# A change to a kernel

A Trainium2 kernel in Tile for eight cores. Each change is traced through the code before it is run; then its result is given, and at the end why.

## The inputs

From the reference program:

~~~python
D_MODEL = 1024
BATCH = 1
SEQ = 512
DEPTH = 1
HEAD_DIM = 64
NSA_HEADS = D_MODEL // 2 // HEAD_DIM
NSA_KV_GROUPS = 2
CMP_BLOCK = 32
CMP_STRIDE = 16
CMP_HIDDEN = 256
SEL_BLOCK = 64
SEL_TOPN = 16
NSA_WINDOW = 512
SWA_HEADS = D_MODEL // 2 // HEAD_DIM
SWA_KV_HEADS = 2
SWA_WINDOW = 128
REL_BUCKETS = 32
REL_MAX_DIST = 128
MEM_LEN = 256
XATTN_HEADS = 4
XATTN_HEAD_DIM = D_MODEL // XATTN_HEADS
D_FF = ((8 * D_MODEL // 3 + 127) // 128) * 128
NSA_WIDTH = NSA_HEADS * HEAD_DIM
NSA_KV_WIDTH = NSA_KV_GROUPS * HEAD_DIM
SWA_WIDTH = SWA_HEADS * HEAD_DIM
SWA_KV_WIDTH = SWA_KV_HEADS * HEAD_DIM
IN_WIDTH = NSA_WIDTH + 6 * NSA_KV_WIDTH + 3 * NSA_HEADS + SWA_WIDTH + 2 * SWA_KV_WIDTH + 2 * D_MODEL
Q_BLOCK = 128
EPS = 1e-6
NEG_INF = -1e30
FORCE = 1e4
kernel_name = 'hybrid_nsa_swa_sink_macaron_layer'
~~~

The reference program's inputs, by name, type and shape, before any split over the cores:

~~~text
x: bfloat16 [1, 512, 1024]
mem: bfloat16 [1, 256, 1024]
norm_ffn1: bfloat16 [1, 1024]
w1_gate: bfloat16 [1, 1024, 2816]
w1_up: bfloat16 [1, 1024, 2816]
w1_down: bfloat16 [1, 2816, 1024]
norm_mix: bfloat16 [1, 1024]
w_in: bfloat16 [1, 1024, 4120]
cmp_pe_k: bfloat16 [1, 32, 64]
cmp_w1_k: bfloat16 [1, 2048, 256]
cmp_w2_k: bfloat16 [1, 256, 64]
cmp_pe_v: bfloat16 [1, 32, 64]
cmp_w1_v: bfloat16 [1, 2048, 256]
cmp_w2_v: bfloat16 [1, 256, 64]
attn_sinks: bfloat16 [1, 8]
rel_bias: bfloat16 [32, 16]
w_up_a: bfloat16 [1, 512, 1024]
w_up_b: bfloat16 [1, 512, 1024]
w_out: bfloat16 [1, 1024, 1024]
norm_xattn: bfloat16 [1, 1024]
norm_mem: bfloat16 [1, 1024]
w_xq: bfloat16 [1, 1024, 1024]
w_xkv: bfloat16 [1, 1024, 2048]
w_xo: bfloat16 [1, 1024, 1024]
norm_ffn2: bfloat16 [1, 1024]
w2_gate: bfloat16 [1, 1024, 2816]
w2_up: bfloat16 [1, 1024, 2816]
w2_down: bfloat16 [1, 2816, 1024]
norm_final: bfloat16 [1024]
~~~

## The kernel

This version passes the check below. Parts that the changes do not touch are left out, as marked.

~~~python
import math
from contextlib import ExitStack
import numpy as np
import ml_dtypes
import concourse.bass as bass
from concourse import mybir
BF = mybir.dt.bfloat16
F32 = mybir.dt.float32
H = mybir.dt.float16
ACT = mybir.ActivationFunctionType
ALU = mybir.AluOpType
AX = mybir.AxisListType
GROUPS = [list(range(8))]
ALL = ("core_a", "core_b", "hbm")
D = 1024
# ... lines 16 to 32 left out
def _bucket(d):
    d = np.maximum(d, 0)
    dm = np.maximum(d, 1).astype(np.float32)
    large = 16 + (np.log(dm / np.float32(16)) / np.float32(math.log(8.0)) * 16).astype(np.int32)
    large = np.minimum(large, 31)
    return np.where(d < 16, d, large)
def _tables():
# ... lines 40 to 49 left out
    sel = np.zeros((128, 3, 2, 4), np.float32)
    for h in range(4):
        sel[rows // 32 == h, :, :, h] = 1.0
    cv = np.zeros((8, 128, 2), np.float32)
    for c in range(8):
        for half in range(2):
            tok = 8 * (half * 32 + rows % 32) + c
            cv[c, :, half] = tok >= 31
    rep = np.zeros((128, 2, 128), np.float32)
    for half in range(2):
        rep[half * 32 + rows % 32, half, rows] = 1.0
    cst = np.concatenate([np.eye(128), np.kron(np.eye(4), np.eye(32)[::-1]), rep.reshape(128, 256), sel.reshape(128, 24)], axis=1)
    return one.reshape(8, 33, 2 * TABW).astype(bf), cst.astype(bf), cv.astype(bf)
def kernel(tc, ins, outs, dbg=None):
    nc = tc.nc
    V, A, PE, G, SP = nc.vector, nc.scalar, nc.tensor, nc.gpsimd, nc.sync
# ... lines 66 to 72 left out
    with ExitStack() as es:
        es.enter_context(tc.manual_schedule())
        sb = es.enter_context(tc.sbuf_pool(name="sb", bufs=1))
        wk = es.enter_context(tc.sbuf_pool(name="wk", bufs=2))
        dr = es.enter_context(tc.tile_pool(name="dr", bufs=1, space=bass.MemoryType.DRAM))
        pp = es.enter_context(tc.psum_pool(name="pp", bufs=6))
        pt = es.enter_context(tc.psum_pool(name="pt", bufs=2))
        def S(name, shape, dt=BF, tag=None, bufs=1):
            return sb.tile(shape, dt, name=name, tag=tag or name, bufs=bufs)
        def PS(shape, dt=F32):
            return pp.tile(shape, dt, name="ps", tag="ps")
        def PT(shape, dt=BF):
            return pt.tile(shape, dt, name="pst", tag="pst")
        def preload(f):
            A.preload_act_table(f)
# ... lines 88 to 94 left out
        A.dma_start(out=rows1[:], in_=ins["norm_ffn1"][0].rearrange("(k p) -> k p", p=128))
        A.dma_start(out=cst[:, 0:128], in_=cst_d[:, 0:128])
        ident, idrev, rep, sel = cst[:, 0:128], cst[:, 128:256], cst[0:64, 256:512], cst[:, 512:536]
# ... lines 98 to 113 left out
        preload(ACT.Sqrt)
# ... lines 115 to 130 left out
        xo_own = S("xown", [32, 2, D])
# ... lines 132 to 134 left out
        cval = S("cval", [128, 2])
        SP.dma_start(out=cval[:], in_=cv_d[bass.ds(pid, 1), :, :].squeeze(0))
# ... lines 137 to 140 left out
        wAB = S("wAB", [128, 8, 1280], tag="r1")
        wC = S("wC", [128, 8, 792])
        wkv = S("wkv", [128, 8, 2, 128])
        SP.dma_start(out=wAB[:, :, 512:1280], in_=win[:, :, 512:1280])
        SP.dma_start(out=wC[:, :, 536:792], in_=win[:, :, 1816:2072])
# ... lines 146 to 157 left out
        idh = S("idh", [128, 128], H)
# ... lines 159 to 162 left out
        sinkf = S("sinkf", [128, 2], F32)
        nsink = S("nsink", [128, 2], F32)
        kcS = S("kcS", [128, 2, 2, 64], H)
        def warm(n):
            ps = PT([128, 512], F32)
            for _ in range(n):
# ... lines 169 to 172 left out
        for _ in range(8):
# ... lines 174 to 176 left out
        def sumsq(tiles, ss, t0):
            for t, xx in enumerate(tiles):
                junk = S(f"jk{nf[0]}{t0}{t}", [128, D], tag=f"jk{t % 2}")
                if t % 2 == 0:
                    A.activation(junk[:], xx, ACT.Square, accum_out=ss[:, t0 + t:t0 + t + 1])
                else:
                    V.scalar_tensor_tensor(junk[:], xx, 1.0, xx, ALU.mult, ALU.mult, accum_out=ss[:, t0 + t:t0 + t + 1])
        def rdiag(ss, n, nt):
            rt = S(f"rt{n}", [128, nt], F32)
            A.activation(rt[:], ss[:], ACT.Sqrt, bias=epst[:], scale=1.0 / D)
            rr = S(f"rr{n}", [128, nt], F32)
            V.reciprocal(rr[:], rt[:])
            dg = [wk.tile([128, 128], H, name=f"dg{t}", tag=f"dg{t}", bufs=1) for t in range(nt)]
            for t in range(nt):
                V.tensor_scalar(dg[t][:], ident, rr[:, t:t + 1], None, ALU.mult)
# ... lines 192 to 199 left out
        def xpose(a):
            for t in range(2):
                pv, pa = PS([128, NV, 128], BF), PS([128, 8 - NV, 128], BF)
# ... lines 203 to 205 left out
                V.tensor_tensor(hv[:, 0:NV], pv[:].rearrange("p k (q r) -> p k q r", r=4),
                                g1F[:, 0:NV].unsqueeze(2).unsqueeze(3).to_broadcast([128, NV, 32, 4]), ALU.mult)
                for ft in range(NV, 8):
                    A.activation(hv[:, ft], pa[:, ft - NV, :].rearrange("p (q r) -> p q r", r=4), ACT.Copy, scale=g1F[:, ft:ft + 1])
        sizes = [128, 128, 96]
        act = [None, None]
        def gate_up(wg, wu, mov, ms, hooks=()):
            pg = {m: PS([128, 2, 256]) for m in ms}
            for k in range(8):
                if k >= 2 and k - 2 < len(hooks):
                    hooks[k - 2]()
                for m in ms:
                    for j, wt in enumerate((wg, wu)):
                        PE.matmul(pg[m][:sizes[m], j, :], wt[:, k, 128 * m:128 * m + sizes[m]], mov(k),
                                  start=(k == 0 and j == 0), stop=(k == 7), skip_group_check=True)
            return pg
        def silu(a, pg, ms, rb=None):
            zts, sgs = {}, {}
            for m in ms:
                z = sizes[m]
                sgs[m] = wk.tile([128, 256], H, name="sg", tag="sg", bufs=3)
                gate = pg[m][:z, 0, :]
                if rb is not None:
                    zts[m] = wk.tile([128, 2, 256], H, name="zt", tag="zt", bufs=3)
                    V.tensor_tensor(zts[m][:z], pg[m][:z], rb[:z].unsqueeze(1).to_broadcast([z, 2, 256]), ALU.mult)
                    gate = zts[m][:z, 0, :]
                A.activation(sgs[m][:z], gate, ACT.Silu)
            for m in ms:
                z = sizes[m]
                up = pg[m][:z, 1, :] if rb is None else zts[m][:z, 1, :]
                V.scalar_tensor_tensor(act[a][:z, m, :], up, 0.5 / FS, sgs[m][:z], ALU.mult, ALU.mult)
        def down_mm(a, wd, fts):
            pss = [PS([128, 2, 256]) for _ in range(len(fts) // 2)]
            for ks in ((0, 1), (2,)):
                for n, ft in enumerate(fts):
                    for kk in ks:
                        PE.matmul(pss[n // 2][:, n % 2, :], wd[:sizes[kk], kk, 128 * ft:128 * ft + 128], act[a][:sizes[kk], kk, :],
                                  start=(kk == 0 and n % 2 == 0), stop=(kk == 2), skip_group_check=True)
            return pss
        def down_out(part, pss, fts):
            for n, ps in enumerate(pss):
                dst = part[:, :, fts[2 * n]:fts[2 * n] + 2, :].rearrange("p s f i -> p f s i")
                src = ps[:].rearrange("p f (s i) -> p f s i", s=8)
                if n % 2 == 0:
                    A.copy(dst, src)
                else:
                    V.tensor_copy(dst, src)
        def a2a(cc, recv, part, n):
            return cc.remote_dma_broadcast_einops(recv, part[:].rearrange("p s f i -> p s (f i)"),
                                                  remote_sem=cc.sems[n], rearrange="R p S f -> S p R f")
        def new_act(i):
            for a in range(2):
                act[a] = S(f"act{i}{a}", [128, 3, 256], H, tag=f"act{a}")
            return [S(f"part{i}_{a}", [128, 8, 8, 32], H, tag=f"part{a}") for a in range(2)]
        class norm:
            def __init__(self, n, xs, Wd):
                self.Wd = Wd
                gc = gcol(n)
                sq = wk.tile([128, 8, Wd], BF, name="sq", tag="sq", bufs=1)
                self.xg = wk.tile([128, 8, Wd], F32, name="xg", tag="xg", bufs=1)
                self.sq = sq
                for p in range(2):
                    A.activation(sq[:, 4 * p:4 * p + 4, :], xs[p], ACT.Square)
                for p in (1, 0):
                    sl = slice(4 * p, 4 * p + 4)
                    V.tensor_tensor(self.xg[:, sl, :], xs[p], gc[:, sl].unsqueeze(2).to_broadcast([128, 4, Wd]), ALU.mult)
            def mm(self):
                self.ps = PS([128, self.Wd])
                for k in range(8):
                    PE.matmul(self.ps[:], ones[:], self.sq[:, k, :], start=(k == 0), stop=(k == 7))
            def post(self, nxt, dsts):
                rt = wk.tile([128, self.Wd], F32, name="frt", tag="frt")
                A.activation(rt[:], self.ps[:], ACT.Sqrt, bias=epst[:], scale=1.0 / D)
                if nxt is not None:
                    preload(nxt)
                rr = wk.tile([128, self.Wd], F32, name="frr", tag="frr")
                V.reciprocal(rr[:], rt[:])
                for dst, fs, ts in dsts:
                    nf_, nt_ = fs.stop - fs.start, ts.stop - ts.start
                    V.tensor_tensor(dst, self.xg[:, fs, ts], rr[:, ts].unsqueeze(1).to_broadcast([128, nf_, nt_]), ALU.mult)
        def halves(t):
            return [t[:, 0:4, :], t[:, 4:8, :]]
        def rsum(recv, first=None):
            out = []
            for p in range(2):
                ps = PS([128, 4, 32])
                if first is not None:
                    for f4 in range(4):
                        ft = 4 * p + f4
                        PE.matmul(ps[:, f4, :], first[:, 128 * ft:128 * ft + 128], ident[0:32, 0:32],
                                  start=(f4 == 0), stop=False, skip_group_check=True)
                out.append(ps)
            for p in range(2):
                for r in range(8):
                    PE.matmul(out[p][:].rearrange("p f i -> p (f i)"), id32[:], recv[:, r, 128 * p:128 * p + 128],
                              start=(first is None and r == 0), stop=(r == 7), skip_group_check=True)
# ... lines 302 to 309 left out
        def mid_consts():
            gps = PT([128, 44])
            PE.transpose(gps[:], rows[:], ident[0:44, 0:44])
            V.tensor_copy(idh[:], ident)
            V.tensor_scalar(id32[:], ident, FS, None, ALU.mult)
            V.tensor_copy(gT[:], gps[:])
            V.tensor_copy(gF[:], gps[:, 0:40])
            V.tensor_copy(kcS[:, :, :, 62], gT[:, 40:44].rearrange("p (j m) -> p j m", j=2))
            V.memset(kcS[:, :, :, 63], 0.0)
            V.tensor_copy(sinkf[:], sink_bf[:])
            V.tensor_copy(relp[:].rearrange("p (w h g) -> p w h g", w=2, h=4), relaug[:].rearrange("p (w g h) -> p w h g", w=2, g=2))
            V.tensor_scalar(nsink[:], sinkf[:], -1.0, None, ALU.mult)
# ... lines 322 to 335 left out
        rrb = S("rrb", [128, 2, 256], F32, tag="kmg")
        def stats(a):
            sumsq([xa[a][:, t, :] for t in range(2)], ss0, 2 * a)
        def stats0():
            stats(1)
            dgs.extend(rdiag(ss0, 0, 4))
            preload(ACT.Silu)
        def spread0():
            psr = PT([128, 4, 128], F32)
            for t in range(4):
                PE.matmul(psr[:, t, :], onesh[:], dgs[t][:], start=True, stop=True, skip_group_check=True)
# ... lines 347 to 357 left out
        ka = S("ka", [128, 2, 8, 160], H)
        va = S("va", [128, 4, 384], H)
        h2 = S("h2", [128, 2, 8, 32], H, tag="hh", bufs=2)
        x1 = S("x1", [128, 8, 64], F32, tag="xr", bufs=2)
        kmg = S("kmg", [128, 8, 128], H)
        cols = [(wAB, 512), (wAB, 640), (wAB, 768), (wAB, 1024), (wC, 536)]
        big = S("big", [128, 7168], H, tag="w2")
        hB = big[:, 0:4096].rearrange("p (a r f) -> p a r f", a=2, r=8)
        cB = big[:, 4096:6144].rearrange("p (r f) -> p r f", r=8)
        gall = big[:, 6144:7168].rearrange("p (r f) -> p r f", r=8)
        if True:
            es_c = ExitStack()
            cc = es_c.enter_context(tc.collective(replica_groups=GROUPS, shared_outs=[rvt[:], ka[:], va[:], big[:]], sems=10))
            inc = [None] * 10
# ... lines 372 to 374 left out
            inc[0] = a2a(cc, rvt[:, 0], part[0], 0)
            cc.wait_inc(cc.sems[0], inc[0], acquire=[rvt[:, 0]])
            fence(rvt[0:1, 0, 7, 0:8])
            for j in range(2):
                SP.dma_start(out=wkv[:, :, j, :],
# ... lines 380 to 385 left out
            bias_load()
            SP.dma_start(out=wC[:, 0:4, 0:536], in_=win[:, 0:4, 1280:1816])
            preload(ACT.Sqrt)
            def kvproj(a):
                psk = PS([128, 5, 32])
                for j, (wt, c0) in enumerate(cols):
                    for k in range(8):
                        PE.matmul(psk[:, j, :], wt[:, k, c0:c0 + 128], h2[:, a, k, :], start=(k == 0), stop=(k == 7))
                kown = wk.tile([128, 160], H, name="kown", tag="kown")
                V.tensor_copy(kown[:], psk[:].rearrange("p j i -> p (j i)"))
                inc[2 + 2 * a] = cc.remote_dma_broadcast_einops(ka[:, a], kown[:], remote_sem=cc.sems[2 + 2 * a], repeat="R p f -> S p R f")
                psv = PS([32, 384])
                for j, (wt, c0) in enumerate([(wAB, 896), (wAB, 1152), (wC, 664)]):
                    for k in range(8):
                        PE.matmul(psv[:, 128 * j:128 * j + 128], h2[:, a, k, :], wt[:, k, c0:c0 + 128], start=(k == 0), stop=(k == 7))
                vown = wk.tile([32, 384], H, name="vown", tag="vown")
                A.copy(vown[:], psv[:])
                inc[3 + 2 * a] = cc.remote_dma_broadcast_einops(va[:, 2 * a:2 * a + 2, :], vown[:], remote_sem=cc.sems[3 + 2 * a],
                                                                repeat="R (a i) c -> S (i R) a c", sizes={"i": 16, "a": 2})
            def h2dst(a):
                return [(h2[:, a, 4 * p:4 * p + 4, :], slice(4 * p, 4 * p + 4), slice(0, 32)) for p in range(2)]
            ps1 = rsum(rvt[:, 0], xo_own[:, 0, :])
            n0 = norm(1, [ps1[0][:], ps1[1][:]], 32)
            for p in range(2):
                V.tensor_copy(x1[:, 4 * p:4 * p + 4, 0:32], ps1[p][:])
            pss = down_mm(1, w1d, (0, 1, 2, 3))
            down_out(part[1], pss, (0, 1, 2, 3))
            n0.mm()
            n0.post(None, h2dst(0))
            pss = down_mm(1, w1d, (4, 5, 6, 7))
            down_out(part[1], pss, (4, 5, 6, 7))
            inc[1] = a2a(cc, rvt[:, 1], part[1], 1)
            cc.wait_inc(cc.sems[1], inc[1], acquire=[rvt[:, 1]])
            kvproj(0)
            dg3 = rdiag(ss3, 3, 2)
            memT = S("memT", [128, 8, 256], H)
            for ft in range(8):
                ps = PS([128, 256])
                for t in range(2):
                    PE.matmul(ps[:, 128 * t:128 * t + 128], memt[t][:, 128 * ft:128 * ft + 128], dg3[t][:], start=True, stop=True)
                if ft % 2:
                    A.activation(memT[:, ft, :], ps[:], ACT.Copy, scale=gcol(3)[:, ft:ft + 1])
                else:
                    V.tensor_scalar(memT[:, ft, :], ps[:], gcol(3)[:, ft:ft + 1], None, ALU.mult)
            fence(rvt[0:1, 1, 7, 0:8])
            SP.dma_start(out=wC[:, 4:8, 0:536], in_=win[:, 4:8, 1280:1816])
            for hh in range(2):
# ... lines 433 to 459 stand in the diff
            psq = PS([128, 4, 64])
            for m in range(4):
                for g in range(2):
                    for k in range(8):
# ... lines 464 to 478 stand in the diff
            SP.dma_start(out=cw2[:, j], in_=W[f"cmp_w2_{k}"].rearrange("(m p) n -> p m n", p=128))
        fence(ka[0:1, 1, 7, 0:8])
        wGs = S("wGs", [128, 8, 2, 128])
        for j in range(2):
            SP.dma_start(out=wGs[:, :, j, :],
                         in_=W["w_in"][:, 2072 + D * j:2072 + D * j + D].rearrange("(k p) (c n) -> c p k n", p=128, c=8)[bass.ds(pid, 1)].squeeze(0))
        late = []
        def pace(dst, src, probe):
            SP.dma_start(out=dst, in_=src)
            late.append(probe)
            if len(late) >= 2:
                fence(late[-2])
        wup = S("wup", [128, 2, 4, D], tag="r1")
        for j, k in ((1, "w_up_b"), (0, "w_up_a")):
            for hh in range(2):
                pace(wup[:, j, 2 * hh:2 * hh + 2], fmaj(k)[:, 2 * hh:2 * hh + 2], wup[0:1, j, 2 * hh:2 * hh + 1, 0:8])
        wout = S("wout", [128, 8, D], tag="w1")
        wxq = S("wxq", [128, 8, D])
        wxo = S("wxo", [128, 8, D])
        for wt, k in ((wout, "w_out"), (wxq, "w_xq"), (wxo, "w_xo")):
            for hh in range(2):
                pace(wt[:, 4 * hh:4 * hh + 4, :], fmaj(k)[:, 4 * hh:4 * hh + 4, :], wt[0:1, 4 * hh:4 * hh + 1, 0:8])
        w2g, w2u, w2d = ffn_w(2, "w2")
        for hh in range(2):
            gu_load(2, w2g, w2u, hh)
        down_load(2, w2d)
        def lin(wt, kk, src, order=None):
            out = [PS([128, 4, 64]) for _ in range(2)]
            for k0 in range(0, kk, 4):
                for m in range(8):
                    for k in range(k0, k0 + 4):
                        PE.matmul(out[m // 4][:, m % 4, :], wt[:, k, 128 * m:128 * m + 128], src[:, k, :],
                                  start=(k == 0 and m % 4 == 0), stop=(k == kk - 1), skip_group_check=True)
            return out
        oTa = S("oTa", [128, 4, 64], H)
        oTb = S("oTb", [128, 4, 64], H)
        kcT = S("kcT", [128, 31], H)
        vc = S("vc", [31, 2, 64], H)
        NMT = S("nmt", [128, 4, 4], F32)
        DEN = S("dent", [128, 4, 4], F32)
        SCT = S("sct", [128, 4, 4], F32)
        def kview(g, j, k0, k1):
            for h in range(2):
                i0, i1 = max(k0 // 8, 32 * h) - 32 * h, min(k1 // 8, 32 * h + 32) - 32 * h
                if i0 < i1:
                    yield 256 * h + 8 * i0 - k0, 8 * (i1 - i0), ka[64 * g:64 * g + 64, h, :, 32 * j + i0:32 * j + i1].rearrange("p r i -> p i r")
        def stage1(u):
            br, half, g = u
            hg = 2 * half + g
            q, kj, k0 = (qb, 4, KB0[half]) if br == 3 else (qa, 1 + br, 0)
            n = NK[half] - k0
            ps = PS([128, 512])
            PE.matmul(ps[:, :n], idrev, bias[br == 3][g][:, 512 - n:512], start=True, stop=False, skip_group_check=True)
            for o, w, kv in kview(g, kj, k0, NK[half]):
                PE.matmul(ps[:, o:o + w], q[64 * g:64 * g + 64, half].rearrange("p m i -> p (m i)"), kv, start=False, stop=True,
                          skip_group_check=True)
            nm = NMT[:, hg, br:br + 1]
            V.tensor_reduce(nm, ps[:, :n], AX.X, ALU.max, negate=True)
            if br == 3:
                V.tensor_tensor(nm, nm, nsink[:, g:g + 1], ALU.min)
            P = wk.tile([128, 512], H, name="P", tag="P", bufs=3)
            A.activation(P[:, :n], ps[:, :n], ACT.Exp, bias=nm, accum_out=DEN[:, hg, br:br + 1])
            return P, n
        def stage2(u, P, n):
            nb = (n + 127) // 128
            w = min(n, 128)
            tp = PT([128, 4, 128], H)
            for b in range(nb):
                PE.transpose(tp[:w, b, :], P[:, 128 * b:128 * b + w], idh[:])
            pT = wk.tile([128, 4, 128], H, name="pT", tag="pT", bufs=3)
            if u[0] == 3:
                A.copy(pT[:w, :nb, :], tp[:w, :nb, :])
            else:
                V.tensor_copy(pT[:w, :nb, :], tp[:w, :nb, :])
            return pT, nb
        def stage3(u, pT, nb, oo):
            br, half, g = u
            for b in range(nb):
                if br == 0:
                    n = 15 if half == 0 else 31
                    PE.matmul(oo, pT[:n, b, :], vc[:n, g, :], start=True, stop=True, skip_group_check=True)
                else:
                    kb, c0 = {1: (0, 0), 2: (0, 128), 3: (KB0[half] // 128, 256)}[br]
                    PE.matmul(oo, pT[:, b, :], va[:, kb + b, c0 + 64 * g:c0 + 64 * g + 64], start=(b == 0), stop=(b == nb - 1),
                              skip_group_check=True)
        def finish(o16, half, g, oT):
# ... lines 565 to 666 stand in the diff
                PE.matmul(psc[64 * g:64 * g + 64, :], cw2[:, 0, ht, :], hid[:, ht, g, :], start=(ht == 0), stop=(ht == 1))
        V.tensor_scalar(kcT[:], psc[:], 0.5, None, ALU.mult)
        psw = PS([31, 2, 64])
        for g in range(2):
# ... lines 671 to 688 stand in the diff
            b0 = 512 - NK[half] + 31
            for g in range(2):
                PE.matmul(psC[g][:, half, :n], idrev, bias[0][g][:, b0:b0 + 16 * (n - 1) + 1:16], start=True, stop=False, skip_group_check=True)
                PE.matmul(psC[g][:, half, :n], qa[64 * g:64 * g + 64, half].rearrange("p m i -> p (m i)"), kcT[64 * g:64 * g + 64, :n],
                          start=False, stop=True, skip_group_check=True)
        PC = wk.tile([128, 4, 32], H, name="PC", tag="PC", bufs=1)
        for half in range(2):
            n = 15 if half == 0 else 31
            for g in range(2):
# ... lines 698 to 704 stand in the diff
            n = 15 if half == 0 else 31
# ... lines 706 to 740 stand in the diff
            sl = slice(4 * p, 4 * p + 4)
            V.scalar_tensor_tensor(mg[0][:, sl, :], gall[:, sl, 0:64], 1.0, psa[p][:], ALU.add, ALU.mult)
            V.tensor_tensor(mrg[:, sl, :], mg[0][:, sl, :], mg[1][:, sl, :], ALU.add)
        ps = lin(wout, 8, mrg)
        x2 = S("x2", [128, 8, 64], F32, tag="xr", bufs=2)
        for p in range(2):
            sl = slice(4 * p, 4 * p + 4)
            V.scalar_tensor_tensor(x2[:, sl, :], ps[p][:], 0.5, x1[:, sl, :], ALU.mult, ALU.add)
        def normed(n, xx, nxt, dsts):
            nn = norm(n, halves(xx), 64)
            warm(3)
            nn.mm()
            warm(4)
            nn.post(nxt, dsts)
        h3 = S("h3", [128, 8, 64], H, tag="hh", bufs=2)
        normed(2, x2, ACT.Exp, [(h3[:, 4 * p:4 * p + 4, :], slice(4 * p, 4 * p + 4), slice(0, 64)) for p in range(2)])
        ps = lin(wxq, 8, h3)
        qx = S("qx", [128, 8, 64], H, tag="mg0")
        V.tensor_scalar(qx[:, 0:4, :], ps[0][:], 1.0 / 16, None, ALU.mult)
        A.activation(qx[:, 4:8, :], ps[1][:], ACT.Copy, scale=1.0 / 16)
        pss = PS([128, 2, 256])
        for hd in range(4):
            for k in range(2):
                PE.matmul(pss[64 * (hd % 2):64 * (hd % 2) + 64, hd // 2, :], qx[:, 2 * hd + k, :], mkv[:, 2 * hd + k, 0:256],
                          start=(k == 0), stop=(k == 1))
        xm = S("xm", [128, 2], F32)
        xden = S("xden", [128, 2], F32)
        xr = S("xrcp", [128, 2], F32)
        px = S("px", [128, 2, 256], H, tag="mg1")
        tp = PT([128, 2, 2, 128], H)
        for j in range(2):
            V.tensor_reduce(xm[:, j:j + 1], pss[:, j, :], AX.X, ALU.max, negate=True)
            A.activation(px[:, j, :], pss[:, j, :], ACT.Exp, bias=xm[:, j:j + 1], accum_out=xden[:, j:j + 1])
        preload(ACT.Sqrt)
        for j in range(2):
            V.reciprocal(xr[:, j:j + 1], xden[:, j:j + 1])
            V.tensor_scalar(px[:, j, :], px[:, j, :], xr[:, j:j + 1], None, ALU.mult)
            for t in range(2):
                PE.transpose(tp[:, j, t, :], px[:, j, 128 * t:128 * t + 128], idh[:])
        pxT = S("pxT", [128, 2, 2, 128], H, tag="mrg")
        V.tensor_copy(pxT[:, 0], tp[:, 0])
        A.copy(pxT[:, 1], tp[:, 1])
        pso = PS([128, 8, 64])
        for hd in range(4):
            for dt in range(2):
                for t in range(2):
                    PE.matmul(pso[:, 2 * hd + dt, :], mkv[:, 2 * hd + dt, 256 + 128 * t:256 + 128 * t + 128],
                              pxT[:, hd // 2, t, 64 * (hd % 2):64 * (hd % 2) + 64], start=(t == 0), stop=(t == 1))
        ox = S("ox", [128, 8, 64], H, tag="kvo")
        V.tensor_copy(ox[:, 0:4, :], pso[:, 0:4, :])
        A.copy(ox[:, 4:8, :], pso[:, 4:8, :])
        ps = lin(wxo, 8, ox)
        x3 = S("x3", [128, 8, 64], F32, tag="xr", bufs=2)
        for p in range(2):
            sl = slice(4 * p, 4 * p + 4)
            V.tensor_tensor(x3[:, sl, :], ps[p][:], x2[:, sl, :], ALU.add)
        h4 = S("h4", [128, 2, 8, 32], H, tag="hh", bufs=2)
        normed(4, x3, ACT.Silu, [(h4[:, a], slice(0, 8), slice(32 * a, 32 * a + 32)) for a in range(2)])
        hA = S("hA", [128, 2, 8, 256], H, tag="rv")
        with tc.collective(replica_groups=GROUPS, shared_outs=[hA[:]], sems=2) as cc:
            incs = [cc.remote_dma_broadcast_einops(hA[:, p], h4[:, p].rearrange("p f i -> p (f i)"),
                                                   remote_sem=cc.sems[p], repeat="R p f -> S p R f") for p in range(2)]
            for p in range(2):
                cc.wait_inc(cc.sems[p], incs[p], acquire=[hA[:, p]])
# ... lines 805 to 808 left out
        x4 = S("x4", [128, 8, 64], F32, tag="xr", bufs=2)
# ... lines 810 to 817 left out
        with tc.collective(replica_groups=GROUPS, shared_outs=[rv2[:], ya[0][:], ya[1][:]], sems=4) as cc:
            def tail1(a):
                ps = rsum(rv2[:, a])
                for p in range(2):
                    V.tensor_tensor(x4[:, 4 * p:4 * p + 4, 32 * a:32 * a + 32], ps[p][:], x3[:, 4 * p:4 * p + 4, 32 * a:32 * a + 32], ALU.add)
# ... lines 823 to 825 left out
            def tail3(a):
# ... lines 827 to 830 left out
                A.copy(yt[a][:, 512:1024], yps[:, 512:1024])
                iy = cc.remote_dma_broadcast_einops(ya[a][:], yt[a][:], remote_sem=cc.sems[2 + a], repeat="R p f -> S p R f")
                cc.wait_inc(cc.sems[2 + a], iy, acquire=[ya[a][:]])
            def store(a):
                for q in range(2):
                    (SP, A)[q].dma_start(out=ov[a, :, 4 * q:4 * q + 4, :], in_=ya[a][:, 4 * q:4 * q + 4, :])
# ... lines 837 to 839 left out
            ii = a2a(cc, rv2[:, 0], part[0], 0)
            cc.wait_inc(cc.sems[0], ii, acquire=[rv2[:, 0]])
# ... lines 842 to 844 left out
            preload(ACT.Sqrt)
# ... lines 846 to 852 left out
            ii = a2a(cc, rv2[:, 1], part[1], 1)
            cc.wait_inc(cc.sems[1], ii, acquire=[rv2[:, 1]])
# ... lines 855 to 862 left out
        if dbg:
            for nme, t in dict(x1=x1, ka=ka, va=va, qa=qa, oTa=oTa, oTb=oTb, x2=x2, x3=x3, x4=x4, mkv=mkv,
                               kcT=kcT, vc=vc, gates=gates, ox=ox).items():
                dbg(nme, t)
~~~

## The check

Each version is built for the chip and then run in the instruction-level simulator with its race detector on. The run must end, and the outputs must be finite and agree with the reference within bounds. A version can fail by a data race, a semaphore race, a deadlock, NaN or inf, wrong values, a read of memory that it has not written, or a refusal by the build. The simulator fills memory that was never written with NaN and refuses most reads of bytes that still belong to an earlier tile. Tile gives a tile its slot at its first write; tiles of one tag take their slots in the order in which the code first writes them, while other ready work may be reordered; a deadlock over slots is found when the kernel is built.

## Change 1, to the kernel above

~~~diff
--- before.py
+++ after.py
@@ -433,27 +433,20 @@
                 SP.dma_start(out=wAB[:, 4 * hh:4 * hh + 4, 0:512], in_=win[:, 4 * hh:4 * hh + 4, 0:512])
             ps1 = rsum(rvt[:, 1], xo_own[:, 1, :])
             n1 = norm(1, [ps1[0][:], ps1[1][:]], 32)
-            kvo = S("kvo", [128, 512], H)
-            psm = PS([128, 256])
-            for k in range(8):
-                PE.matmul(psm[:], wkv[:, k, 0, :], memT[:, k, :], start=(k == 0), stop=(k == 7))
             n1.mm()
             n1.post(ACT.Exp, h2dst(1))
             for p in range(2):
                 A.copy(x1[:, 4 * p:4 * p + 4, 32:64], ps1[p][:])
-            A.copy(kvo[:, 0:256], psm[:])
-            psm2 = PS([128, 2, 128])
-            for t in range(2):
-                for k in range(8):
-                    PE.matmul(psm2[:, t, :], memT[:, k, 128 * t:128 * t + 128], wkv[:, k, 1, :], start=(k == 0), stop=(k == 7))
-            A.copy(kvo[:, 256:512], psm2[:].rearrange("p t n -> p (t n)"))
+            for a in (0,):
+                cc.wait_inc(cc.sems[2 + 2 * a], inc[2 + 2 * a], acquire=[ka[:, a]])
+                cc.wait_inc(cc.sems[3 + 2 * a], inc[3 + 2 * a], acquire=[va[:, 2 * a:2 * a + 2, :]])
+            V.tensor_copy(kmg[:].rearrange("p r (j i) -> p r j i", j=2)[:, :, :, 0:32], ka[:, 0, :, 0:64].rearrange("p r (j i) -> p r j i", j=2))
             kvproj(1)
             for a in range(2):
                 inc[6 + a] = cc.remote_dma_broadcast_einops(hB[:, a], h2[:, a].rearrange("p f i -> p (f i)"), remote_sem=cc.sems[6 + a],
                                                             repeat="R p f -> S p R f")
-                cc.wait_inc(cc.sems[2 + 2 * a], inc[2 + 2 * a], acquire=[ka[:, a]])
-                cc.wait_inc(cc.sems[3 + 2 * a], inc[3 + 2 * a], acquire=[va[:, 2 * a:2 * a + 2, :]])
-        V.tensor_copy(kmg[:].rearrange("p r (j i) -> p r j i", j=2)[:, :, :, 0:32], ka[:, 0, :, 0:64].rearrange("p r (j i) -> p r j i", j=2))
+            cc.wait_inc(cc.sems[4], inc[4], acquire=[ka[:, 1]])
+            cc.wait_inc(cc.sems[5], inc[5], acquire=[va[:, 2:4, :]])
         qa = S("qa", [128, 2, 4, 32], H)
         qb = S("qb", [128, 2, 4, 32], H)
         def qproj(q, wt, c0):
@@ -464,15 +457,7 @@
                         PE.matmul(psq[64 * g:64 * g + 64, m, :], wt[:, k, c0 + 256 * g + 64 * m:c0 + 256 * g + 64 * m + 64], h2[:, :, k, :],
                                   start=(k == 0), stop=(k == 7))
             V.tensor_scalar(q[:], psq[:].rearrange("p m (a i) -> p a m i", a=2), 0.125, None, ALU.mult)
-        qproj(qb, wC, 24)
-        psg = PS([64, 24])
-        for a in range(2):
-            for k in range(8):
-                PE.matmul(psg[32 * a:32 * a + 32], h2[:, a, k, :], wC[:, k, 0:24], start=(k == 0), stop=(k == 7))
-        gth = S("gth", [64, 24], H)
-        A.activation(gth[:], psg[:], ACT.Tanh, scale=0.5)
-        qproj(qa, wAB, 0)
-        cw1 = S("cw1", [128, 2, 2, 256], tag="memT")
+        cw1 = S("cw1", [128, 2, 2, 256], tag="xa1")
         cw2 = S("cw2", [128, 2, 2, 64])
         for j, k in enumerate("kv"):
             SP.dma_start(out=cw1[:, j], in_=W[f"cmp_w1_{k}"].rearrange("(m p) n -> p m n", p=128))
@@ -565,102 +550,107 @@
             for par in range(2):
                 PE.matmul(oT[64 * par:64 * par + 64, 2 * g:2 * g + 2, 32 * half:32 * half + 32], o16[:],
                           idh[:].rearrange("p (a b i) -> p b a i", a=2, b=2)[:, par], start=True, stop=True, skip_group_check=True)
-        ooB = PS([128, 4, 64])
-        ooA = [PS([128, 2, 3, 64]) for _ in range(2)]
+        oo = [PS([128, 8, 64]) for _ in range(2)]
         pipe = []
-        def push(u, done):
-            pipe.append([u, done, stage1(u)])
-            if len(pipe) >= 2:
-                e = pipe[-2]
-                e[2] = stage2(e[0], *e[2])
-            if len(pipe) >= 3:
-                e = pipe[-3]
-                e[1](e[0], *e[2])
+        def push(u):
+            pipe.append([u, stage1(u)])
+            n = len(pipe)
+            if n >= 3:
+                pipe[n - 3].append(stage2(pipe[n - 3][0], *pipe[n - 3][1]))
+            if n >= 4:
+                out(pipe[n - 4])
+        def out(e):
+            br, half, g = e[0]
+            stage3(e[0], *e[2], oo[half][:, 2 * br + g, :])
         def flush():
-            e = pipe[-1]
-            e[2] = stage2(e[0], *e[2])
-            for e in pipe[-2:]:
-                e[1](e[0], *e[2])
-            pipe.clear()
-        def doneB(u, pT, nb):
-            br, half, g = u
-            stage3(u, pT, nb, ooB[:, 2 * half + g, :])
-        def doneA(u, pT, nb):
-            br, half, g = u
-            stage3(u, pT, nb, ooA[half][:, g, br, :])
-        push((3, 0, 0), doneB)
-        push((3, 0, 1), doneB)
-        push((1, 0, 0), doneA)
-        push((1, 0, 1), doneA)
+            n = len(pipe)
+            for k in range(3):
+                e = pipe[n - 3 + k]
+                if len(e) < 3:
+                    e.append(stage2(e[0], *e[1]))
+                out(e)
+        def seg(half, br, g):
+            return oo[half][:, 2 * br + g, :]
+        qproj(qb, wC, 24)
+        push((3, 0, 0))
+        push((3, 0, 1))
+        qproj(qa, wAB, 0)
+        psg = PS([64, 24])
+        for a in range(2):
+            for k in range(8):
+                PE.matmul(psg[32 * a:32 * a + 32], h2[:, a, k, :], wC[:, k, 0:24], start=(k == 0), stop=(k == 7))
+        gth = S("gth", [64, 24], H)
+        A.activation(gth[:], psg[:], ACT.Tanh, scale=0.5)
+        push((1, 0, 0))
         V.tensor_copy(kmg[:].rearrange("p r (j i) -> p r j i", j=2)[:, :, :, 32:64], ka[:, 1, :, 0:64].rearrange("p r (j i) -> p r j i", j=2))
         for j in range(2):
             for g in range(2):
                 for p in range(2):
                     G.tensor_copy(kcS[64 * p:64 * p + 64, j, :, 31 * g:31 * g + 31],
                                   kmg[64 * g:64 * g + 64, bass.ds((pidg % 2) * 4 + p, 2, 2), bass.ds(pidg // 2 + 64 * j, 31, 2)])
+        push((1, 0, 1))
+        gt = PS([128, 2, 24])
+        for half in range(2):
+            PE.matmul(gt[:, half, :], rep[:, 128 * half:128 * half + 128], gth[:], start=True, stop=True)
+        push((2, 0, 0))
+        gsel = S("gsel", [128, 2, 24], F32)
+        for half in range(2):
+            V.scalar_tensor_tensor(gsel[:, half, :], gt[:, half, :], 1.0, sel, ALU.add, ALU.mult)
+        graw = S("graw", [128, 2, 6], F32)
+        V.tensor_reduce(graw[:], gsel[:].rearrange("p a (b h) -> p a b h", h=4), AX.X, ALU.add)
+        push((2, 0, 1))
+        gates = S("gates", [128, 2, 3, 2], F32)
+        V.tensor_scalar(gates[:], graw[:].rearrange("p a (b g) -> p a b g", g=2), 0.5, None, ALU.mult)
+        for half in range(2):
+            V.tensor_scalar(gates[:, half, 0, :], gates[:, half, 0, :], cval[:, half:half + 1], None, ALU.mult)
         cpart = S("cpart", [128, 4, 64], H)
         gsh = S("gsh", [128, 8, 128], H, tag="part0")
         mkv = S("mkv", [128, 8, 512], H, tag="hT")
-        if True:
-            push((2, 0, 0), doneA)
-            push((2, 0, 1), doneA)
-            push((3, 1, 0), doneB)
-            psp = PS([128, 4, 64])
-            for j in range(2):
-                for ht in range(2):
-                    for m in range(2):
-                        PE.matmul(psp[:, 2 * j + ht, :], cw1[:, j, m, 128 * ht:128 * ht + 128], kcS[:, j, m, :], start=(m == 0), stop=(m == 1))
-            V.tensor_copy(cpart[:], psp[:])
-            inc[8] = cc.remote_dma_broadcast_einops(cB, cpart[:].rearrange("p a n -> p (a n)"), remote_sem=cc.sems[8], repeat="R p f -> S p R f")
-            cc.wait_inc(cc.sems[8], inc[8], acquire=[cB])
-            for a in range(2):
-                cc.wait_inc(cc.sems[6 + a], inc[6 + a], acquire=[hB[:, a]])
-            push((3, 1, 1), doneB)
-            push((1, 1, 0), doneA)
-            push((1, 1, 1), doneA)
-            es_in = S("es_in", [128, 2, 2], F32)
-            V.tensor_tensor(es_in[:], NMT[:, :, 3].rearrange("p (a g) -> p a g", a=2), sinkf[:].unsqueeze(1).to_broadcast([128, 2, 2]), ALU.add)
-            es_o = S("es_o", [128, 4], F32)
-            A.activation(es_o[:], es_in[:].rearrange("p a g -> p (a g)"), ACT.Exp)
-            V.tensor_tensor(SCT[:, :, 3], DEN[:, :, 3], es_o[:], ALU.add)
-            V.reciprocal(SCT[:, :, 3], SCT[:, :, 3])
-            o16s = [wk.tile([128, 64], H, name="o16", tag="o16", bufs=4) for _ in range(4)]
-            for hg in range(4):
-                V.tensor_scalar(o16s[hg][:], ooB[:, hg, :], SCT[:, hg, 3:4], None, ALU.mult)
-            oTBp = PS([128, 4, 64])
-            for half in range(2):
-                for g in range(2):
-                    finish(o16s[2 * half + g], half, g, oTBp)
-            V.tensor_copy(oTb[:], oTBp[:])
-            psh = PS([128, 4, 64])
-            for r in range(8):
-                PE.matmul(psh[:].rearrange("p a n -> p (a n)"), idh[:], cB[:, r, :], start=(r == 0), stop=(r == 7))
-            pbias = S("pbias", [128, 4], F32)
-            V.tensor_copy(pbias[:], psh[:, :, 62])
-            hx = S("hx", [128, 4, 62], F32, tag="jk0")
-            V.tensor_tensor(hx[:], psh[:, :, 0:62], pbias[:].unsqueeze(2).to_broadcast([128, 4, 62]), ALU.add)
-            hu = S("hu", [128, 4, 62], F32, tag="jk1")
-            V.tensor_tensor(hu[:], hx[:], hx[:], ALU.mult)
-            V.tensor_scalar(hu[:], hu[:], 0.044715, 1.0, ALU.mult, ALU.add)
-            V.tensor_tensor(hu[:], hu[:], hx[:], ALU.mult)
-            hth = S("hth", [128, 4, 62], F32, tag="xown")
-            A.activation(hth[:], hu[:], ACT.Tanh, scale=math.sqrt(2.0 / math.pi))
-            def gate_half(j):
-                psx = PS([128, 2, 8, 32])
-                for k in range(8):
-                    PE.matmul(psx[:], wGs[:, k, j, :], hB[:, :, :, 32 * k:32 * k + 32], start=(k == 0), stop=(k == 7))
-                A.activation(gsh[:, :, 64 * j:64 * j + 64].rearrange("p r (a i) -> p a r i", a=2), psx[:], ACT.Tanh, scale=0.5)
-            gate_half(1)
+        psp = PS([128, 4, 64])
+        for j in range(2):
+            for ht in range(2):
+                for m in range(2):
+                    PE.matmul(psp[:, 2 * j + ht, :], cw1[:, j, m, 128 * ht:128 * ht + 128], kcS[:, j, m, :], start=(m == 0), stop=(m == 1))
+        V.tensor_copy(cpart[:], psp[:])
+        inc[8] = cc.remote_dma_broadcast_einops(cB, cpart[:].rearrange("p a n -> p (a n)"), remote_sem=cc.sems[8], repeat="R p f -> S p R f")
+        push((3, 1, 0))
+        push((3, 1, 1))
+        kvo = S("kvo", [128, 512], H)
+        psm = PS([128, 2, 256])
+        for k in range(8):
+            PE.matmul(psm[:, 0, :], wkv[:, k, 0, :], memT[:, k, :], start=(k == 0), stop=(k == 7))
+        push((1, 1, 0))
+        for t in range(2):
+            for k in range(8):
+                PE.matmul(psm[:, 1, 128 * t:128 * t + 128], memT[:, k, 128 * t:128 * t + 128], wkv[:, k, 1, :], start=(k == 0), stop=(k == 7))
+        A.copy(kvo[:], psm[:].rearrange("p a n -> p (a n)"))
+        cc.wait_inc(cc.sems[8], inc[8], acquire=[cB])
+        for a in range(2):
+            cc.wait_inc(cc.sems[6 + a], inc[6 + a], acquire=[hB[:, a]])
+        psh = PS([128, 4, 64])
+        for r in range(8):
+            PE.matmul(psh[:].rearrange("p a n -> p (a n)"), idh[:], cB[:, r, :], start=(r == 0), stop=(r == 7))
+        push((1, 1, 1))
+        pbias = S("pbias", [128, 4], F32)
+        V.tensor_copy(pbias[:], psh[:, :, 62])
+        hx = S("hx", [128, 4, 62], F32, tag="jk0")
+        V.tensor_tensor(hx[:], psh[:, :, 0:62], pbias[:].unsqueeze(2).to_broadcast([128, 4, 62]), ALU.add)
+        hu = S("hu", [128, 4, 62], F32, tag="jk1")
+        V.tensor_tensor(hu[:], hx[:], hx[:], ALU.mult)
+        V.tensor_scalar(hu[:], hu[:], 0.044715, 1.0, ALU.mult, ALU.add)
+        V.tensor_tensor(hu[:], hu[:], hx[:], ALU.mult)
+        hth = S("hth", [128, 4, 62], F32, tag="xown")
+        A.activation(hth[:], hu[:], ACT.Tanh, scale=math.sqrt(2.0 / math.pi))
         hid = S("hid", [128, 4, 2, 31], H)
         V.scalar_tensor_tensor(hid[:].rearrange("p a g n -> p (a g n)"), hth[:].rearrange("p a n -> p (a n)"), 1.0,
                                hx[:].rearrange("p a n -> p (a n)"), ALU.add, ALU.mult)
-        gate_half(0)
-        inc[9] = cc.remote_dma_broadcast_einops(gall, gsh[:], remote_sem=cc.sems[9], rearrange="R p S f -> S p R f")
-        cc.wait_inc(cc.sems[9], inc[9], acquire=[gall])
-        es_c.close()
-        with tc.collective(replica_groups=GROUPS, shared_outs=[mkv[:]], sems=1) as cc:
-            i2 = cc.remote_dma_broadcast_einops(mkv[:], kvo[:], remote_sem=cc.sems[0], repeat="R p f -> S p R f")
-            cc.wait_inc(cc.sems[0], i2, acquire=[mkv[:]])
+        def gate_half(j):
+            psx = PS([128, 2, 8, 32])
+            for k in range(8):
+                PE.matmul(psx[:], wGs[:, k, j, :], hB[:, :, :, 32 * k:32 * k + 32], start=(k == 0), stop=(k == 7))
+            A.activation(gsh[:, :, 64 * j:64 * j + 64].rearrange("p r (a i) -> p a r i", a=2), psx[:], ACT.Tanh, scale=0.5)
+        gate_half(1)
+        push((2, 1, 0))
         psc = PS([128, 31])
         for g in range(2):
             for ht in range(2):
@@ -671,18 +661,7 @@
             for ht in range(2):
                 PE.matmul(psw[:, g, :], hid[:, 2 + ht, g, :], cw2[:, 1, ht, :], start=(ht == 0), stop=(ht == 1))
         V.tensor_scalar(vc[:], psw[:], 0.5, None, ALU.mult)
-        gt = PS([128, 2, 24])
-        for half in range(2):
-            PE.matmul(gt[:, half, :], rep[:, 128 * half:128 * half + 128], gth[:], start=True, stop=True)
-        gsel = S("gsel", [128, 2, 24], F32)
-        for half in range(2):
-            V.scalar_tensor_tensor(gsel[:, half, :], gt[:, half, :], 1.0, sel, ALU.add, ALU.mult)
-        graw = S("graw", [128, 2, 6], F32)
-        V.tensor_reduce(graw[:], gsel[:].rearrange("p a (b h) -> p a b h", h=4), AX.X, ALU.add)
-        gates = S("gates", [128, 2, 3, 2], F32)
-        V.tensor_scalar(gates[:], graw[:].rearrange("p a (b g) -> p a b g", g=2), 0.5, None, ALU.mult)
-        for half in range(2):
-            V.tensor_scalar(gates[:, half, 0, :], gates[:, half, 0, :], cval[:, half:half + 1], None, ALU.mult)
+        push((2, 1, 1))
         psC = [PS([128, 2, 31]) for _ in range(2)]
         for half in range(2):
             n = 15 if half == 0 else 31
@@ -698,7 +677,27 @@
                 hg = 2 * half + g
                 V.tensor_reduce(NMT[:, hg, 0:1], psC[g][:, half, :n], AX.X, ALU.max, negate=True)
                 A.activation(PC[:, hg, :n], psC[g][:, half, :n], ACT.Exp, bias=NMT[:, hg, 0:1], accum_out=DEN[:, hg, 0:1])
-        push((2, 1, 0), doneA)
+        es_in = S("es_in", [128, 2, 2], F32)
+        V.tensor_tensor(es_in[:], NMT[:, :, 3].rearrange("p (a g) -> p a g", a=2), sinkf[:].unsqueeze(1).to_broadcast([128, 2, 2]), ALU.add)
+        es_o = S("es_o", [128, 4], F32)
+        A.activation(es_o[:], es_in[:].rearrange("p a g -> p (a g)"), ACT.Exp)
+        gate_half(0)
+        inc[9] = cc.remote_dma_broadcast_einops(gall, gsh[:], remote_sem=cc.sems[9], rearrange="R p S f -> S p R f")
+        cc.wait_inc(cc.sems[9], inc[9], acquire=[gall])
+        es_c.close()
+        with tc.collective(replica_groups=GROUPS, shared_outs=[mkv[:]], sems=1) as cc:
+            i2 = cc.remote_dma_broadcast_einops(mkv[:], kvo[:], remote_sem=cc.sems[0], repeat="R p f -> S p R f")
+            cc.wait_inc(cc.sems[0], i2, acquire=[mkv[:]])
+        V.tensor_tensor(SCT[:, :, 3], DEN[:, :, 3], es_o[:], ALU.add)
+        V.reciprocal(SCT[:, :, 3], SCT[:, :, 3])
+        o16s = [wk.tile([128, 64], H, name="o16", tag="o16", bufs=4) for _ in range(4)]
+        for hg in range(4):
+            V.tensor_scalar(o16s[hg][:], seg(hg // 2, 3, hg % 2), SCT[:, hg, 3:4], None, ALU.mult)
+        oTBp = PS([128, 4, 64])
+        for half in range(2):
+            for g in range(2):
+                finish(o16s[2 * half + g], half, g, oTBp)
+        V.tensor_copy(oTb[:], oTBp[:])
         tpC = PT([128, 4, 128], H)
         pTC = wk.tile([32, 4, 128], H, name="pTC", tag="pTC", bufs=1)
         for half in range(2):
@@ -706,35 +705,34 @@
             for g in range(2):
                 PE.transpose(tpC[:n, 2 * half + g, :], PC[:, 2 * half + g, :n], idh[:])
             V.tensor_copy(pTC[:n, 2 * half:2 * half + 2, :], tpC[:n, 2 * half:2 * half + 2, :])
-        push((2, 1, 1), doneA)
-        psb = lin(wup[:, 1], 4, oTb)
+        flush()
         for half in range(2):
             n = 15 if half == 0 else 31
             for g in range(2):
-                PE.matmul(ooA[half][:, g, 0, :], pTC[:n, 2 * half + g, :], vc[:n, g, :], start=True, stop=True, skip_group_check=True)
+                PE.matmul(seg(half, 0, g), pTC[:n, 2 * half + g, :], vc[:n, g, :], start=True, stop=True, skip_group_check=True)
+        psb = lin(wup[:, 1], 4, oTb)
         mg = [S(f"mg{j}", [128, 8, 64], H) for j in range(2)]
         V.reciprocal(SCT[:, :, 0:3], DEN[:, :, 0:3])
         for half in range(2):
             V.tensor_tensor(SCT[:, 2 * half:2 * half + 2, 0:3], SCT[:, 2 * half:2 * half + 2, 0:3],
                             gates[:, half].rearrange("p b g -> p g b"), ALU.mult)
-        flush()
         oTAp = PS([128, 4, 64])
         t1s = [wk.tile([128, 64], F32, name="t1", tag="t1", bufs=4) for _ in range(4)]
         t2s = [wk.tile([128, 64], F32, name="t2", tag="t2", bufs=4) for _ in range(4)]
         order = [(h, g) for h in range(2) for g in range(2)]
         for h, g in order:
-            V.tensor_scalar(t1s[2 * h + g][:], ooA[h][:, g, 0, :], SCT[:, 2 * h + g, 0:1], None, ALU.mult)
+            V.tensor_scalar(t1s[2 * h + g][:], seg(h, 1, g), SCT[:, 2 * h + g, 1:2], None, ALU.mult)
         for h, g in order:
-            V.scalar_tensor_tensor(t2s[2 * h + g][:], ooA[h][:, g, 1, :], SCT[:, 2 * h + g, 1:2], t1s[2 * h + g][:], ALU.mult, ALU.add)
+            V.scalar_tensor_tensor(t2s[2 * h + g][:], seg(h, 2, g), SCT[:, 2 * h + g, 2:3], t1s[2 * h + g][:], ALU.mult, ALU.add)
+        preload(ACT.Sqrt)
+        for h, g in order:
+            o16 = wk.tile([128, 64], H, name="o16", tag="o16", bufs=4)
+            V.scalar_tensor_tensor(o16[:], seg(h, 0, g), SCT[:, 2 * h + g, 0:1], t2s[2 * h + g][:], ALU.mult, ALU.add)
+            finish(o16, h, g, oTAp)
+        V.tensor_copy(oTa[:], oTAp[:])
         for p in range(2):
             sl = slice(4 * p, 4 * p + 4)
             V.scalar_tensor_tensor(mg[1][:, sl, :], gall[:, sl, 64:128], 1.0, psb[p][:], ALU.add, ALU.mult)
-        preload(ACT.Sqrt)
-        for h, g in order:
-            o16 = wk.tile([128, 64], H, name="o16", tag="o16", bufs=4)
-            V.scalar_tensor_tensor(o16[:], ooA[h][:, g, 2, :], SCT[:, 2 * h + g, 2:3], t2s[2 * h + g][:], ALU.mult, ALU.add)
-            finish(o16, h, g, oTAp)
-        V.tensor_copy(oTa[:], oTAp[:])
         psa = lin(wup[:, 0], 4, oTa)
         mrg = S("mrg", [128, 8, 64], H)
         for p in range(2):
~~~

### Trace

1. The hunks, in order.
 - Hunk 1: removes the early `kvo`/`psm`/`psm2` block. It moves the waits on sems 2 and 3 and the first `kmg` copy ahead of `kvproj(1)`, and leaves the waits on sems 4 and 5 after the `hB` sends.
 - Hunk 2: removes `qproj(qb)`, `psg`, `gth` and `qproj(qa)` from this place. `cw1` changes tag from `memT` to `xa1`.
 - Hunk 3: `ooB` and `ooA` (three PSUM tiles) become `oo`, two tiles of [128, 8, 64]. The pipe is one stage deeper, and projections, gates, `psp`, `kvo`, `psh` and `hid` are interleaved with the pushes.
 - Hunk 4: moves `gt` and `gates` up and `push((2, 1, 1))` down.
 - Hunk 5: `es_in`, `gate_half(0)`, the send on sem 9, the `mkv` collective and branch 3 output come after `psC`.
 - Hunk 6: `flush()` comes before the compressed-branch matmuls, the sum order is 1, 2, 0, and `mg[1]` comes later.

2. Semaphores. `cc` has `sems=10`. Sends: 0 and 1 in the exchanges, 2 and 3 in `kvproj(0)`, 4 and 5 in `kvproj(1)`, 6 and 7 for `hB`, 8 for `cB`, 9 for `gall`. The loop `for a in (0,)` gives indices 2 and 3 with `ka[:, 0]` and `va[:, 0:2]`. The explicit lines give 4 and 5 with `ka[:, 1]` and `va[:, 2:4, :]`, the same pairs as the old loop made. Sems 8, 6 and 7 are waited after the `kvo` copy, and 9 before `es_c.close()`. Each index has one send and one wait. Could a core wait on sem 2 while a peer cannot send? Every core issues both sends of `kvproj(0)` before its own wait, and nothing those need waits for sem 2 or 3. No cross-core cycle forms.

3. Early `kmg`. The copy reads `ka[:, 0, :, 0:64]` after `acquire=[ka[:, a]]` with a = 0. Peers may then be writing `ka[:, 1]`, which is elements 1280 to 2559 of each partition row, while the copy stays within 0 to 1279. The second half is copied after the wait on sem 4. `rrb` shares tag `kmg`; it appears as the scale passed to `silu`, which produces `act`, and `down_mm(1, ...)` consumes `act[1]` earlier in the code. `G.tensor_copy` into `kcS` follows both `kmg` copies, and `psp` follows that.

4. `cw1` under `xa1`. `memT` is now read until the `psm[:, 1, ...]` matmuls, so sharing its tag would make `cw1` wait for reads after `psp`, which itself needs `cw1`. The change of tag avoids that. The `xa` tile declarations are left out; visible uses of `xa[1]` are in `stats`, ahead of this point. `cw1` is 2048 bytes per partition, so growth is at most that if the tag is new.

5. Late reads of `wAB`. `wAB` has tag `r1` with one buffer, and `wup` has `tag="r1"`. The first `pace(wup[...])` is now ahead in the code of `qproj(qa, wAB, 0)`. Is this a slot deadlock? The SP load of `wup` waits for the release of `wAB`, whose last reader is that PE projection. PE before it runs `qproj(qb, wC, 24)` and two `stage1` calls, needing `wC`, `h2`, `bias`, `ka` and the `wAB` columns.
 The printed loads of these precede `wup` on SP: `wAB[:, :, 512:1280]` and `wC[:, :, 536:792]` at the start, `wC[:, 0:4, 0:536]` after `bias_load()`, the `0:512` columns in the `hh` loop, and `wC[:, 4:8, 0:536]` just before that loop. `bias_load()` is called earlier too. PE needs nothing that SP issues after `wup`, so SP stalls and then continues. Ready work on other engines may pass the blocked first write. The body of `fence` is left out; its visible use is to hold back SP loads. The wait closes without a cycle on the printed lines.

6. Pipe by hand. Push order: 0 (3,0,0), 1 (3,0,1), 2 (1,0,0), 3 (1,0,1), 4 (2,0,0), 5 (2,0,1), 6 (3,1,0), 7 (3,1,1), 8 (1,1,0), 9 (1,1,1), 10 (2,1,0), 11 (2,1,1).
 - At n = 3, `stage2` runs on entry 0. At n = 4, entry 1 is transposed and entry 0 goes out, the first write of `oo[0]`.
 - At n = 10, entry 7 is transposed and entry 6 goes out, the first write of `oo[1]`.
 - At n = 12, entry 9 is transposed and entry 8 goes out.
 - `flush` takes 9, 10, 11: entry 9 has length 3 and only goes out; 10 and 11 get `stage2` first. All twelve go out once, and `e[2]` is always the (pT, nb) pair.

7. Rotating buffers. `P` has three: when entry n is written, n-1 and n-2 are still untransposed and n-3 was transposed in the preceding push. Three live fit. `pT` has three: when entry n-2 is written, only n-3 awaits output. `PT` tiles are copied out in their own call, and `tpC` is copied before `flush`. `o16` has four buffers: the four of branch 3 are read by `finish` before the next four are made.

8. PSUM slots, six in `pp`. During `psm` the live set is `oo[0]`, `psm` and a score tile. During `psh` with push n = 10 it is `oo[0]`, `oo[1]`, `psh` and a score tile: four. `psC` makes two plus the two `oo`; its Exp reads precede the `psx` of `gate_half(0)`, so at most five. Later `oo` twice, two `psb` and `oTAp` make five. `psa` comes after `oTa` is copied and `mg[1]` has read `psb`. No first write needs a seventh slot.

9. Bank sharing in `oo`. Each tile is 8 × 64 × 4 = 2048 bytes, one bank, with columns 2·br+g from 0 to 7. Could a `start=True` of one branch destroy another's sum? The Trainium skill's PSUM page says the flag clears bits over the whole bank for the quadrants but leaves data. Every `stage3` group runs from b = 0 to nb-1 without another group in that bank between its matmuls, so no open sum loses its bits. The compressed-branch writes are single matmuls after `flush`. VectorE reads `seg(…, 3, …)` before `flush` writes more of `oo[1]`; PE and VectorE on one bank would collide, but Tile orders same-bank accesses within a tensor. VectorE's reads wait on `es_o` and on the entries already put out into the same `oo` tile, all earlier, so that order has no cycle.

10. `psm` as one tile: 2 × 256 × 4 = 2048 bytes. The K group stops at k = 7 before the V groups start, and the two V groups run one after the other. Clearing the bits leaves the finished K data. `push((1, 1, 0))` between them writes other tiles. The copy puts K in `kvo` columns 0–255 and V at 256+128t, as `mkv` is later read. `ox` under tag `kvo` comes after the send.

11. Values and first reads. `es_in` reads NMT column 3 after all four branch-3 pushes. `gates` is built after `gth`, `gt` and `gsel`. `hid` precedes `psc` and `psw`; `kcT` and `vc` precede `psC` and the branch-0 matmuls. The reciprocal of `DEN[:, :, 0:3]` comes after every push and the PC exponentials. Terms use `SCT` columns 1, 2, 0 with segments 1, 2, 0: the same sum in another order. `gall` is acquired before `mg[1]`. Each new VectorE form has one PSUM tensor input, as the PSUM page requires, and the rest in SBUF.

12. Weighing. No certain fault appears. The riskiest new access is the `wup` load into the slot of `wAB`; it closes because everything `qproj(qa, wAB, 0)` needs was issued on SP earlier. The remaining doubt is the unseen `xa1` tile and `fence`. The forecast is that the check passes.

Verdict before the run: it passes the check (chance of passing: 80 in 100).

### Result

The version passed the check.

## Why change 1 passed

A near version deadlocked:

~~~text
concourse.bass_interp.DeadlockException: Deadlock detected!
Tile cw1_839 (needed by I-841, InstDMACopy from kernel.py::463) is waiting for a slot of tag 'memT' of pool 'sb' (bufs=1); all of that tag's slots are held by memT_671.
If the tiles on a line above must be live at the same time, raise bufs= for their tag or give some of them another tag.
Core 0, ins I-842, InstDMACopy from kernel.py::464 deadlocked waiting for instruction I-841, InstDMACopy from kernel.py::463 to start in instruction I-842
Core 0, ins I-843, InstDMACopy from kernel.py::463 deadlocked waiting for instruction I-842, InstDMACopy from kernel.py::464 to start in instruction I-843
[cut]
~~~

From that version to this one:

~~~diff
--- before.py
+++ after.py
@@ -458,5 +458,5 @@
                                   start=(k == 0), stop=(k == 7))
             V.tensor_scalar(q[:], psq[:].rearrange("p m (a i) -> p a m i", a=2), 0.125, None, ALU.mult)
-        cw1 = S("cw1", [128, 2, 2, 256], tag="memT")
+        cw1 = S("cw1", [128, 2, 2, 256], tag="xa1")
         cw2 = S("cw2", [128, 2, 2, 64])
         for j, k in enumerate("kv"):
~~~

The easiest place to break is the slot for `cw1`. The change moves the last reads of `memT` far down: the `psm[:, 0, :]` and `psm[:, 1, ...]` matmuls for `kvo` now follow `psp`, and `psp` reads `cw1`. In the near version `cw1` still had `tag="memT"` with one buffer, so its first write needed `memT` released. That release needs the late `psm` matmuls, which stand on PE behind `psp` (which reads `cw1`) and behind other work. The message names this: `cw1_839` waits for a slot of tag 'memT' held by `memT_671`, and the following SP loads queue behind I-841. The rest of the message is cut. In the printed code the cycle closes through `psp`: of the PE work ahead of the `psm` matmuls, it alone reads something that SP loads from I-841 on.

`cw1 = S("cw1", [128, 2, 2, 256], tag="xa1")` removes that edge. The visible reader of `xa[1]`, `stats(1)` called from `stats0`, belongs to the first norm, well before. The old code could share `memT` because `psm` and `psm2` were finished before `cw1` was loaded.

The similar wait, `wup` on `wAB`'s slot under tag `r1`, ends: `qproj(qa, wAB, 0)` needs nothing SP loads after `wup` in the printed lines.

On a chip. No chip run of this version is shown, and a pass in the simulator leaves that open.

The trace in hindsight. The forecast was right. Step 4 decided it: it saw that `memT` is now read after `psp` and that `psp` needs `cw1`. Step 5 tested the other tile with late reads, `wAB`, rightly.

Step 1 is false on one point: `push((2, 1, 1))` moves up, from behind the `pTC` copies to ahead of `psC`, not down. Step 6 counts the pushes in the new order, so nothing rests on the slip. Step 8 holds when recounted: `push((1, 1, 0))` is n = 9, which outputs entry 5, so only `oo[0]` is written and the live set during `psm` is as stated.

Steps 4 and 5 leaned on left-out lines: the `xa` declarations and the body of `fence`. The run settles both doubts for this build, and the SBUF space too.

To carry over. When a change moves a tile's last reads later under `tc.manual_schedule()`, look at every tile that takes its slot by tag: if no other slot of the tag is free, its first write must not be needed by work that stands before those reads on the same engine.
